# A change to a kernel

A Trainium2 kernel in raw Bass for eight cores. Each change is traced through the code before it is run; then its result is given, and at the end why.

## The inputs

From the reference program:

~~~python
D_MODEL = 2048
BATCH = 8
SEQ = 2048
DEPTH = 1
N_META = 16
POOL_WIDTH = D_MODEL // 2
POOL_WINDOWS = (2, 4, 8, 16)
N_POOL_GROUPS = len(POOL_WINDOWS)
POOL_GROUP_DIM = POOL_WIDTH // N_POOL_GROUPS
CONV_WIDTH = D_MODEL // 2
CONV_KERNEL = 31
D_FF = 4 * D_MODEL
IN_COLS = POOL_WIDTH + 2 * CONV_WIDTH + 2 * D_MODEL
RMS_EPS = 1e-6
LN_EPS = 1e-5
def setup_inputs(seed: int = 0) -> dict:
    key = jax.random.key(seed)
    ks = jax.random.split(key, 24)
    f32 = jnp.float32
    n = lambda k, shape, s: jax.random.normal(k, shape, f32) * s
    gain = lambda k, shape: 1.0 + 0.05 * jax.random.normal(k, shape, f32)
    return {
        "x": jax.random.normal(ks[0], (BATCH, SEQ, D_MODEL), f32),
        "meta": n(ks[1], (N_META, D_MODEL), 1.0),
        "g_pre_mix": gain(ks[2], (DEPTH, D_MODEL)),
        "w_in": n(ks[3], (DEPTH, D_MODEL, IN_COLS), D_MODEL ** -0.5),
        "w_pool_grp": n(ks[4], (DEPTH, N_POOL_GROUPS, POOL_GROUP_DIM, POOL_GROUP_DIM), POOL_GROUP_DIM ** -0.5),
        "pool_scale": gain(ks[5], (DEPTH, POOL_WIDTH)),
        "w_pool_out": n(ks[6], (DEPTH, POOL_WIDTH, D_MODEL), POOL_WIDTH ** -0.5),
        "w_dw": n(ks[7], (DEPTH, CONV_KERNEL, CONV_WIDTH), CONV_KERNEL ** -0.5),
        "b_dw": n(ks[8], (DEPTH, CONV_WIDTH), 0.02),
        "conv_ln_g": gain(ks[9], (DEPTH, CONV_WIDTH)),
        "conv_ln_b": n(ks[10], (DEPTH, CONV_WIDTH), 0.02),
        "w_conv_out": n(ks[11], (DEPTH, CONV_WIDTH, D_MODEL), CONV_WIDTH ** -0.5),
        "w_o": n(ks[12], (DEPTH, D_MODEL, D_MODEL), D_MODEL ** -0.5),
        "g_post_mix": gain(ks[13], (DEPTH, D_MODEL)),
        "g_pre_mlp": gain(ks[14], (DEPTH, D_MODEL)),
        "w_up": n(ks[15], (DEPTH, D_MODEL, D_FF), D_MODEL ** -0.5),
        "w_down": n(ks[16], (DEPTH, D_FF, D_MODEL), D_FF ** -0.5),
        "g_post_mlp": gain(ks[17], (DEPTH, D_MODEL)),
    }
~~~

## The kernel

This version passes the check below. Parts that the changes do not touch are left out, as marked.

~~~python
import contextlib
import itertools
import numpy as np
import concourse.bass as bass
import concourse.mybir as mybir
from concourse.bass_utils import run_bass_kernel_spmd
F32 = mybir.dt.float32
BF16 = mybir.dt.bfloat16
F16 = mybir.dt.float16
AF = mybir.ActivationFunctionType
ALU = mybir.AluOpType
AX = mybir.AxisListType
# ... lines 13 to 17 left out
TP = 1024
NPASS = SEQ // TP
# ... lines 20 to 37 left out
    def at(self, sem, *step):
        if self.strict:
            return self.value[(sem,) + step]
        return self.value.get((sem,) + step, 1)
# ... lines 42 to 44 left out
    def wait_ge(self, sem, n):
        return self
# ... lines 47 to 50 left out
def build_program():
# ... lines 52 to 72 left out
        return nc.alloc_sbuf_tensor_at(f"{name}_{cnt[0]}", list(shape), dt, offset=off).ap()
    ptr = [SB_BASE]
    def room(nbytes):
        at = ptr[0]
        ptr[0] += (nbytes + 31) // 32 * 32
        return at
    cst = sb(room(344 * 4), [128, 344], F32, "cst")
    wdw = cst[:, 0:248]
    gpm, gpl, gqm, gql = (cst[:, 248 + 16 * i:264 + 16 * i] for i in range(4))
    psc, bdw, lng, lnb = (cst[:, 312 + 8 * i:320 + 8 * i] for i in range(4))
    ones_f = sb(room(512), [128, 128], F32, "ones")
    eps = sb(room(12), [128, 3], F32, "eps")
    halo_z = sb(room(480), [128, 8, 15], F32, "haloz")
    halo_a = sb(room(480), [128, 8, 30], BF16, "haloa")
    wgrp = sb(room(4096), [128, 4, 2, 256], BF16, "wgrp")
    R0 = room(4 * 8192)
    U0 = room(32768)
    F0 = room(65536)
    H0 = room(32768)
    A0 = room(8 * 1056 * 2)
    P0 = room(16384)
    S0 = room(22528)
    SLOT_AT = [R0 + 8192 * i for i in range(4)] + [A0, A0 + 8192, P0, P0 + 8192]
    slots = [sb(SLOT_AT[i], [128, 4096], BF16, f"slot{i}") for i in range(8)]
    slots_up = [sb(SLOT_AT[i], [128, 16, 256], F16, f"slotup{i}") for i in range(4)]
    U = sb(U0, [128, 2, 16, 512], BF16, "u")
    raw = sb(A0, [128, 16, 512], BF16, "raw")
    un = sb(U0, [128, 2, 16, 512], F16, "un")
    sm1, sm2, sm4 = (sb(A0 + 8192 * i, [128, 8, 512], F16, f"sm{i}") for i in range(3))
    wsum = [sb(at, [128, 3, 8, 128], F16, "wsum") for at in (A0 + 24576, S0 + 4096)]
    F = sb(F0, [128, 2, 16, 512], F32, "f")
    zx = [sb(F0 + 4160 * i, [128, 1040], F32, f"zx{i}") for i in range(4)]
    gsa = [sb(F0 + 32768 * h, [128, 16, 512], BF16, f"gsa{h}") for h in range(2)]
    gsb = [sb(F0 + 32768 * h + 16384, [128, 16, 512], BF16, f"gsb{h}") for h in range(2)]
    hid = sb(H0, [128, 16, TP], BF16, "hid")
    cc = sb(H0, [128, 8, TP], F32, "cc")
    pB = [[sb(H0 + 4096 * j + 2048 * h, [128, 512], BF16, f"pB{j}_{h}") for j in range(8)] for h in range(2)]
    hsq = sb(H0, [128, 8, 512], F32, "hsq")
    vst = sb(H0 + 16384, [128, 2, TP], F32, "vst")
    sgst = sb(H0 + 24576, [128, 2, TP], F32, "sgst")
    aa = sb(A0, [128, 8, 1056], BF16, "aa")
    pA = sb(P0, [128, 8, TP], BF16, "pA")
    def piece(i, name):
        return sb(S0 + 2048 * i, [128, 512], F32, name)
    acs, acq = piece(0, "acs"), piece(1, "acq")
    csq = [piece(2 + i, f"csq{i}") for i in range(2)]
    sa = [[sb(U0 + 16384 * (1 - h) + 2048 * i, [128, 512], F32, f"sa{h}{i}") for i in range(8)] for h in range(2)]
    idle = piece(4, "idle")
    tb = [piece(6 + i, f"tb{i}") for i in range(2)]
    pt = [sb(S0 + 8192 + 4160 * i, [128, 1040], F32, f"pt{i}") for i in range(2)]
    accY, accH, r_o = piece(8, "accY"), piece(9, "accH"), piece(10, "ro")
    e4 = [piece(i, f"e4{i}") for i in range(2)]
    r_h = [piece(i, f"rh{i}") for i in range(2)]
    snap = [piece(i, f"snap{i}") for i in (5, 6, 7)] + [sb(A0 + 30720, [128, 512], F32, "snapx")] + [
        piece(i, f"snap{i}") for i in (0, 1)]
    hqs = [piece(2 + i, f"hqs{i}") for i in range(3)]
    NRS = 3
    rs = [piece(5 + i, f"rs{i}") for i in range(NRS)]
    x_r = [accY, accH]
    n_r = [r_o, piece(9, "rn1")]
    i_r = [r_o, piece(7, "ri1")]
    xsq0 = [accY, accH]
    metaT = sb(S0 + 2048, [128, 16, 16], F32, "metaT")
    msq = sb(S0 + 3072, [128, 16, 16], F32, "msq")
    vm = sb(S0, [128, 8, 16], F32, "vm")
    sgm = sb(S0 + 512, [128, 8, 16], F32, "sgm")
    uTm = sb(S0 + 1024, [128, 16, 16], BF16, "uTm")
    mss = sb(S0 + 1536, [128, 16], F32, "mss")
    mrt = sb(S0 + 1600, [128, 16], F32, "mrt")
    rowA = [cc[:, i, 0:512] for i in range(8)]
    rowB = [sb(H0 + 16384 + 2048 * i, [128, 512], F32, f"rowB{i}") for i in range(8)]
    rowX = [piece(2 + i, f"rowX{i}") for i in range(3)]
    rowV = [piece(2 + i, f"rowV{i}") for i in range(6)]
    rowU = sb(U0, [128, 16, 512], F32, "rowU")
    banks = [nc.alloc_psum_tensor(f"pb{i}", [128, 512], F32).ap() for i in range(8)]
    GATES = [(kind, t) for t in range(8) for kind in ("ga", "gb") if (kind, t) not in (("gb", 1), ("gb", 2))]
    FRONT = [("v", 0), ("g", 0), ("z", 0), ("z", 1), ("gb", 1), ("gb", 2), ("v", 1), ("g", 1), ("z", 2), ("z", 3), ("v", 2),
             ("g", 2), ("v", 3), ("g", 3)] + GATES
    FULL, LATE = (0, 1, 2, 3, 4, 5), (6, 7)
    IN_AT = {"z": 0, "v": 4, "g": 8, "ga": 12, "gb": 20}
# ... lines 153 to 159 stand in the diff
    def add_tile(name, src, slot):
        i = len(tiles)
        tile_to.append(slots_up[slot].rearrange("p k c -> p (k c)") if name[0] == "up" and name[2] > 0 else slots[slot])
        tile_no[name] = i
        tiles.append(src)
        slot_of.append(slot)
        slot_before.append(users[slot][-1] if users[slot] else None)
        users[slot].append(i)
        slot_use.append(len(users[slot]))
    after_conv, after_pool, after_sums = {}, {}, {}
    HALVED = [w_po_d[i] for i in range(4)] + [w_co_d[i] for i in range(4)] + [w_o_d[i] for i in range(8)]
    for s in range(NPASS):
        ahead = [((kind, s, t), w_in_d[IN_AT[kind] + t]) for kind, t in FRONT]
        for h in range(2):
            for og in range(4):
                ahead += [(("po", s, h, og), w_half_d[og]), (("co", s, h, og), w_half_d[4 + og])]
            if h == 0:
                ahead += [(("wo", s, 0, t), w_half_d[8 + t]) for t in range(8)]
        ring = itertools.cycle(range(4))
        for i, (name, src) in enumerate(ahead):
            add_tile(name, src, i + 2 if s == 0 and i in (4, 5) else next(ring))
        for t in range(8):
            add_tile(("wo", s, 1, t), w_half_d[8 + t], t)
        for q in range(4):
            for t in range(8):
                add_tile(("up", s, q, t), w_up_d[q * 8 + t], t if q == 0 else t % 4)
            for t in range(8):
# ... lines 187 to 193 stand in the diff
            after_pool[tile_no["wo", s, 1, t]] = s
    def cols(s, h):
        return slice(s * TP + h * 512, s * TP + h * 512 + 512)
    def groups(s):
        if s + 1 < NPASS:
            return [(0, 0, 512), (1, 0, 512)]
        return [(0, 0, 512), (1, 0, 256), (1, 256, 256)]
    LAST = NPASS - 1
    T = Counts()
    BK = {}
    with contextlib.ExitStack() as es:
        def semaphore(name):
            return es.enter_context(nc.semaphore("s_" + name))
        mm_done, act_done, dve_done = semaphore("mm_done"), semaphore("act_done"), semaphore("dve_done")
        tile_in = [semaphore(f"tile{i}") for i in range(8)]
        x0_in = [semaphore(f"x0_{i}") for i in range(8)]
        x1_in = [semaphore(f"x1_{i}") for i in range(4)]
        rowA_in = [semaphore(f"rowA{i}") for i in range(8)]
        rowB_in = [semaphore(f"rowB{i}") for i in range(8)]
        rowX_in = [semaphore(f"rowX{i}") for i in range(3)]
        rowV_in = [semaphore(f"rowV{i}") for i in range(6)]
        rowU_in = [semaphore(f"rowU{i}") for i in range(4)]
        h_kept = [semaphore(f"h_kept{i}") for i in range(2)]
        out_kept = [semaphore(f"out_kept{i}") for i in range(2)]
        halved = semaphore("halved")
        cst_in, meta_in, wgrp_in = (semaphore(n) for n in ("cst_in", "meta_in", "wgrp_in"))
        block = es.enter_context(nc.Block())
        def bank_of(*step):
            return banks[BK.get(step, 0)]
        def rowX_no(s, h, k):
            return (s - 1) * 32 + h * 16 + k
        def rowV_no(kind, s, h, k):
            return ((s - 1) * 64 if kind == "U" else s * 64 + 32) + h * 16 + k
        def tensor(e):
            ring = [0]
            freed = [None] * 8
            def take(i, step, by):
                if freed[i] is not None:
                    who, st = freed[i]
                    e.wait_ge(act_done if who == "act" else dve_done, T.at(who, *st))
                freed[i] = (by, step)
                BK[step] = i
                return banks[i]
            def next_bank(step, by):
                i = ring[0] % 6
                ring[0] += 1
                return take(i, step, by)
            def arrive(name):
                i = tile_no[name]
                e.wait_ge(tile_in[slot_of[i]], 16 * slot_use[i])
                return slots[slot_of[i]]
            def leave(name):
                T.value[("mm", "tile", tile_no[name])] = T.now["mm"]
            def group(step, by, w, n, c0, nk, rhs, pace=None, cols_n=512):
                bk = next_bank(step, by)
                for k in range(nk):
                    if pace is not None:
                        pace(k)
                    inst = e.matmul(bk[:, 0:cols_n], lhsT=w[:, k * n + c0:k * n + c0 + 128], rhs=rhs(k), start=(k == 0),
                                    stop=(k == nk - 1))
                inst.then_inc(mm_done, T.up("mm", *step))
            def raw_tile(kind, h, w):
                steps = [(kind, 0, oc, h) for oc in range(2)]
                bks = [next_bank(step, "act" if h == 1 and kind != "z" else "dve") for step in steps]
                for k in range(16):
                    if kind == "v" and h == 1:
                        e.wait_ge(dve_done, T.at("dve", "ux", h, k))
                    elif kind == "v":
                        e.wait_ge(act_done, T.at("act", "ux", h, k))
                    for oc in range(2):
                        inst = e.matmul(bks[oc], lhsT=w[:, k * 256 + oc * 128:k * 256 + oc * 128 + 128], rhs=raw[:, k, :],
                                        start=(k == 0), stop=(k == 15))
                        if k == 15:
                            inst.then_inc(mm_done, T.up("mm", *steps[oc]))
            def meta_group(kind, j, w, c0, i):
                step = ("m" + kind, j)
                bk = take(6 + i, step, "act")
                for k in range(16):
                    inst = e.matmul(bk[:, 0:16], lhsT=w[:, k * 256 + c0:k * 256 + c0 + 128], rhs=uTm[:, k, :],
                                    start=(k == 0), stop=(k == 15))
                inst.then_inc(mm_done, T.up("mm", *step))
            def ones_sum(step, acc, by, bk=6, n=512, c0=0):
                b = take(bk, step, by)
                e.matmul(b[:, c0:c0 + n], lhsT=ones_f, rhs=acc, start=True, stop=True).then_inc(
                    mm_done, T.up("mm", *step))
# ... lines 279 to 284 left out
            def in_tile(kind, s, t, w, halves):
                for h in halves:
                    for oc in range(2):
                        group((kind, s, 2 * t + oc, h), "act", w, 256, oc * 128, 16, lambda k: U[:, h, k, :], u_pace(s, h))
            def in_tile_pairs(kind, s, t, w, n_gate):
                for oc in range(2):
                    for h in range(2):
                        group((kind, s, 2 * t + oc, h), "act", w, 256, oc * 128, 16, lambda k: U[:, h, k, :], u_pace(s, h))
# ... lines 293 to 298 left out
            for s in range(NPASS):
# ... lines 300 to 327 left out
                def group_maps():
                    if s == 0:
                        e.wait_ge(wgrp_in, 16)
                    for g in range(4):
                        e.wait_ge(dve_done, T.at("dve", "dsb", s, 2 * g + 1))
                        for h in range(2):
                            for dj in range(2):
# ... lines 335 to 339 left out
                                inst.then_inc(mm_done, T.up("mm", "grp", s, 2 * g + dj, h))
# ... lines 341 to 372 left out
                def out_tile(h, t):
                    w = arrive(("wo", s, h, t))
                    for oc in range(2):
# ... lines 376 to 378 left out
                        group(("y", s, h, 2 * t + oc), "dve", w, 256, oc * 128, 16, lambda k: U[:, h, k, :], pace)
                    leave(("wo", s, h, t))
                def branches(h):
                    for pr in range(8 + AHEAD):
# ... lines 383 to 387 left out
                        if pr >= AHEAD - 1 and pr - AHEAD + 1 < 8:
                            convolved(h, pr - AHEAD + 1)
# ... lines 390 to 397 left out
                def up_tile(q, t, halves):
                    w = arrive(("up", s, q, t))
                    for oc in range(2):
                        for h in halves:
# ... lines 402 to 404 left out
                            group(("up", s, q, 2 * t + oc, h), "act", w, 256, oc * 128, 16, lambda k: U[:, h, k, :], pace)
# ... lines 406 to 410 left out
                def dn_first(q, steps, w):
                    at = [next_bank(step, "dve") for step, oc, h in steps]
                    for k0, k1 in ((0, 14), (14, 16)):
                        for bk, (step, oc, h) in zip(at, steps):
                            for k in range(k0, k1):
                                e.wait_ge(act_done, T.at("act", "hid", s, q, k, h))
                                inst = e.matmul(bk, lhsT=w[:, k * 256 + oc * 128:k * 256 + oc * 128 + 128],
                                                rhs=hid[:, k, h * 512:(h + 1) * 512], start=(k == 0), stop=(k == 15))
                            if k1 == 16:
                                inst.then_inc(mm_done, T.up("mm", *step))
                def dn_tile(q, t):
                    w = arrive(("dn", s, q, t))
                    if t == 0 and q > 0:
                        dn_first(q, [(("dn", s, q, oc, h), oc, h) for oc in range(2) for h in range(2)], w)
                    else:
                        for oc in range(2):
                            for h in range(2):
                                pace = None
                                if t == 0 and oc == 0:
                                    pace = lambda k: e.wait_ge(dve_done, T.at("dve", "hid", s, q, k, h))
                                group(("dn", s, q, 2 * t + oc, h), "dve", w, 256, oc * 128, 16,
                                      lambda k: hid[:, k, h * 512:(h + 1) * 512], pace)
# ... lines 433 to 436 left out
                    leave(("dn", s, q, t))
                def product(step, by, rhs, w):
# ... lines 439 to 441 left out
                    inst.then_inc(mm_done, T.up("mm", *step))
                def seven(q):
                    for t in range(8):
# ... lines 445 to 456 left out
                        product(("p5", s, q, t), "dve", lambda k: sm1[:, k, :], lambda k: ws[:, 0, k, :])
                        product(("p3", s, q, t), "dve", lambda k: sm4[:, k, :], lambda k: w[:, 8 + k, 128:256])
# ... lines 459 to 475 left out
                for g, (h, c0, n) in enumerate(groups(s)):
                    for t in range(8):
                        w = arrive(("dn", s, 3, t))
                        if t == 0 and g == 0:
                            dn_first(3, [(("dn3", s, g, oc), oc, 0) for oc in range(2)], w)
                        else:
                            for oc in range(2):
                                pace = None
                                if t == 0 and oc == 0 and c0 == 0:
                                    pace = lambda k: e.wait_ge(act_done, T.at("act", "hid", s, 3, k, h))
                                group(("dn3", s, g, 2 * t + oc), "dve", w, 256, oc * 128, 16,
                                      lambda k: hid[:, k, h * 512 + c0:h * 512 + c0 + n], pace, n)
                        leave(("dn", s, 3, t))
# ... lines 489 to 492 left out
            last = len(groups(LAST)) - 1
            h, c0, n = groups(LAST)[last]
            e.wait_ge(dve_done, T.at("dve", "af", LAST, last, 15))
            ones_sum(("NF", LAST, last), (accY, accH)[h][:, c0:c0 + n], "act", 6, n)
        def scalar(e):
            def root(step, dst, n=512, bias=eps[:, 0:1]):
                e.wait_ge(mm_done, T.at("mm", *step))
# ... lines 500 to 525 left out
            def in_evict(kind, s, j, h):
                e.wait_ge(mm_done, T.at("mm", kind, s, j, h))
# ... lines 528 to 558 left out
            def meta_evict(kind, j):
                e.wait_ge(mm_done, T.at("mm", "m" + kind, j))
# ... lines 561 to 589 left out
            for s in range(NPASS):
# ... lines 591 to 595 left out
                def group_evict():
                    for g in range(4):
                        for h in range(2):
                            e.wait_ge(mm_done, T.at("mm", "grp", s, 2 * g + 1, h))
# ... lines 600 to 604 left out
                def raw_copy(kind, held):
                    for j in range(2):
                        e.wait_ge(mm_done, T.at("mm", kind, 0, j, 1))
# ... lines 608 to 676 left out
                def y_evict(h, oc):
                    e.wait_ge(mm_done, T.at("mm", "y", s, h, oc))
# ... lines 679 to 683 left out
                def mlp_in(h, k):
# ... lines 685 to 687 left out
                    e.activation(out=U[:, h, k, :], in_=F[:, h, k, :], func=AF.Copy, scale=gpl[:, k:k + 1]).then_inc(
                        act_done, T.up("act", "u2", s, h, k))
                def h_square(h, k, n):
                    if k == 0:
                        if h == 0:
                            e.wait_ge(mm_done, T.at("mm", "NO", s, 1))
# ... lines 694 to 697 left out
                def relu(q, jj, h, n):
                    e.wait_ge(mm_done, T.at("mm", "up", s, q, jj, h))
# ... lines 700 to 743 left out
                e.wait_ge(dve_done, T.at("dve", "dn", s, 0, 15, 1))
                def relu_square(q, t, oc, h, n):
# ... lines 746 to 750 left out
                    e.activation(out=hid[:, j, h * 512:(h + 1) * 512], in_=snap[n % 6], func=AF.Square).then_inc(
                        act_done, T.up("act", "hid", s, q, j, h))
                    T.value[("act", "snap", s, n)] = T.now["act"]
                for q in range(1, 4):
                    for t in range(8):
                        n = ((q - 1) * 8 + t) * 4
                        e.wait_ge(mm_done, T.at("mm", "p1", s, q, t))
# ... lines 758 to 777 left out
                for g, (h, c0, w) in enumerate(groups(s)):
                    for oc in range(16):
# ... lines 780 to 783 left out
                        if s == LAST:
# ... lines 785 to 789 left out
            last = len(groups(LAST)) - 1
            h, c0, w = groups(LAST)[last]
            root(("NF", LAST, last), e4[h][:, c0:c0 + w], w)
        def vector(e):
# ... lines 794 to 804 left out
            def raw_u(k):
                e.wait_ge(x1_in[k // 4], 16)
                if k == 0:
                    e.wait_ge(mm_done, T.at("mm", "v", 0, 1, 0))
# ... lines 809 to 816 left out
            def scaled(h, k):
                e.scalar_tensor_tensor(out=U[:, h, k, :], in0=F[:, h, k, :], scalar=gpm[:, k:k + 1], in1=i_r[h],
                                       op0=ALU.mult, op1=ALU.mult).then_inc(dve_done, T.up("dve", "u", 0, h, k))
            def raw_evict(kind, h):
                half = slice(h * 512, (h + 1) * 512)
                for j in range(2):
                    e.wait_ge(mm_done, T.at("mm", kind, 0, j, h))
# ... lines 824 to 867 left out
            def tail(s, h, k):
# ... lines 869 to 871 left out
                if k > 0:
                    n = rowV_no("H", s, h, k - 1)
                    e.wait_ge(rowV_in[n % 6], 16 * (n // 6 + 1))
                    e.wait_ge(dve_done, T.at("dve", "fr", s, h, k - 1))
                    add(F[:, h, k - 1, :], F[:, h, k - 1, :], rowV[n % 6], "fin", s, h, k - 1)
            def last_tail(g, i):
                h, c0, w = groups(LAST)[g]
                part = F[:, h, 4 * i:4 * i + 4, c0:c0 + w]
                e.wait_ge(act_done, T.at("act", "fg", LAST, g, 4 * i + 3))
                e.tensor_tensor(out=part, in0=part, in1=e4[h][:, c0:c0 + w].unsqueeze(1).broadcast_to([128, 4, w]),
                                op=ALU.mult).then_inc(dve_done, T.up("dve", "fr", LAST, g, i))
                if c0 == 0:
                    e.wait_ge(rowU_in[i], 16 * (h + 1))
                e.wait_ge(dve_done, T.at("dve", "fr", LAST, g, i))
                add(part, part, rowU[:, 4 * i:4 * i + 4, c0:c0 + w], "fin", LAST, g, i)
            for s in range(NPASS):
# ... lines 888 to 891 left out
                def glu(j):
# ... lines 893 to 897 left out
                    if s == 0 and j == 0:
                        e.wait_ge(mm_done, T.at("mm", "z", 0, 1, 1))
# ... lines 900 to 935 left out
                def pool(j):
                    z = zx[j % 4]
                    if s == 0 and j == 0:
                        e.wait_ge(mm_done, T.at("mm", "tile", tile_no["gb", 0, 2]))
# ... lines 940 to 968 left out
                def ln_stats(h):
                    e.wait_ge(mm_done, T.at("mm", "lnq", s, h))
# ... lines 971 to 987 left out
                def gate_a(h, pr):
                    ring = sa[h]
                    for j in (2 * pr, 2 * pr + 1):
                        e.wait_ge(mm_done, T.at("mm", "ya", s, h, j))
# ... lines 992 to 995 left out
                def gate_b(h, pr):
                    ring = sa[h]
                    for j in (2 * pr, 2 * pr + 1):
                        e.wait_ge(mm_done, T.at("mm", "yb", s, h, j))
# ... lines 1000 to 1003 left out
                    for j in (2 * pr, 2 * pr + 1):
                        e.wait_ge(dve_done, T.at("dve", "yb", s, h, j))
                        add(U[:, h, j, :], tb[j % 2], ring[j % len(ring)], "m", s, h, j)
# ... lines 1007 to 1031 left out
                def square_hid(q, jj, h, n):
                    e.wait_ge(act_done, T.at("act", "up", s, q, jj, h))
                    e.tensor_tensor(out=hid[:, jj, h * 512:(h + 1) * 512], in0=rs[n % NRS], in1=rs[n % NRS],
                                    op=ALU.mult).then_inc(dve_done, T.up("dve", "hid", s, q, jj, h))
# ... lines 1036 to 1079 left out
                for pr in range(AHEAD):
                    gate_a(0, pr)
                for pr in range(8):
                    gate_b(0, pr)
                    if pr + AHEAD < 8:
                        gate_a(0, pr + AHEAD)
# ... lines 1086 to 1107 left out
                for pr in range(AHEAD):
                    gate_a(1, pr)
                inverse(r_o, "NO", s, 0)
                for pr in range(8):
                    gate_b(1, pr)
                    if pr + AHEAD < 8:
                        gate_a(1, pr + AHEAD)
# ... lines 1115 to 1144 left out
                def unit(h, k):
                    if h == 0 and k == 0:
                        e.wait_ge(mm_done, T.at("mm", "up", s, 0, 15, 1))
# ... lines 1148 to 1161 left out
                def w_sum(q, t, i):
                    w, to = slots_up[t % 4], wsum[t % 2]
                    b11, b12, b21, b22 = w[:, 0:8, 0:128], w[:, 0:8, 128:256], w[:, 8:16, 0:128], w[:, 8:16, 128:256]
                    if i == 0:
                        n = tile_no["up", s, q, t]
                        e.wait_ge(tile_in[slot_of[n]], 16 * slot_use[n])
                        if t >= 2:
                            e.wait_ge(mm_done, T.at("mm", "p4", s, q, t - 2))
                        elif q > 1:
                            e.wait_ge(mm_done, T.at("mm", "p4", s, q - 1, t + 6))
# ... lines 1172 to 1176 left out
                def plus(to, a, read, q, t, *step):
                    e.wait_ge(mm_done, T.at("mm", read, s, q, t))
                    add(to, bank_of(read, s, q, t), a, *step)
                def combine(q, t, ahead):
# ... lines 1181 to 1198 left out
                    plus(low, low, "p5", q, t, "low", s, q, t)
                    if n >= 4:
                        e.wait_ge(act_done, T.at("act", "snap", s, n - 3))
                    plus(c22, high, "p5", q, t, "up", s, q, 2 * t + 1, 1)
                    T.value[("dve", "p5", s, q, t)] = T.now.get("dve", 1)
                    if ahead:
                        w_sum(q, t + 1, 3)
                    e.wait_ge(dve_done, T.at("dve", "low", s, q, t))
                    plus(low, low, "p3", q, t, "up", s, q, 2 * t + 1, 0)
                    T.value[("dve", "p3", s, q, t)] = T.now.get("dve", 1)
                    e.wait_ge(dve_done, T.at("dve", "up", s, q, 2 * t + 1, 1))
                    plus(high, high, "p4", q, t, "up", s, q, 2 * t, 1)
                    T.value[("dve", "p4", s, q, t)] = T.now.get("dve", 1)
                for oc in range(16):
                    for k in (2 * oc, 2 * oc + 1):
                        if k < 16:
                            unit(0, k)
                            unit(1, k)
                    for h in range(2):
                        if oc == 0:
                            e.wait_ge(h_kept[h], 16 * (s + 1))
                            e.wait_ge(dve_done, T.at("dve", "r2", s, h))
                        e.wait_ge(mm_done, T.at("mm", "dn", s, 0, oc, h))
                        e.wait_ge(dve_done, T.at("dve", "un", s, h, oc))
                        e.tensor_tensor(out=F[:, h, oc, :], in0=bank_of("dn", s, 0, oc, h), in1=r_2[h],
                                        op=ALU.mult).then_inc(dve_done, T.up("dve", "dn", s, 0, oc, h))
                    if oc == 13:
                        for i in range(4):
                            w_sum(1, 0, i)
                    if oc >= 8:
                        tok_sums(oc - 8)
                for q in range(1, 4):
                    for t in range(8):
                        if q == 1 and t == 0:
                            e.wait_ge(dve_done, T.at("dve", "sm4", s, 7))
                        combine(q, t, t < 7)
                        if q == 2 and t == 1 and s + 1 < NPASS:
                            inverse(n_r[0], "N1", s + 1, 0)
                            inverse(n_r[1], "N1", s + 1, 1)
                    if q < 3:
                        for oc in range(16):
                            if oc == 14:
                                for i in range(4):
                                    w_sum(q + 1, 0, i)
                            for h in range(2):
                                e.wait_ge(mm_done, T.at("mm", "dn", s, q, oc, h))
                                add(F[:, h, oc, :], bank_of("dn", s, q, oc, h), F[:, h, oc, :], "dn", s, q, oc, h)
                                if q == 1 and s + 1 < NPASS:
                                    i = oc * 2 + h
                                    hh, k = i // 16, i % 16
                                    acc = x_r[hh]
                                    e.wait_ge(act_done, T.at("act", "q1", s + 1, hh, k))
                                    if k == 0:
                                        e.tensor_copy(out=acc, in_=banks[7]).then_inc(
                                            dve_done, T.up("dve", "a1", s + 1, hh, 0))
                                    else:
                                        add(acc, banks[7], acc, "a1", s + 1, hh, k)
                def f_sum(g, oc):
                    h, c0, w = groups(s)[g]
                    acc = (accY, accH)[h][:, c0:c0 + w]
                    e.wait_ge(act_done, T.at("act", "fq", s, g, oc))
                    if oc > 0:
                        e.wait_ge(dve_done, T.at("dve", "af", s, g, oc - 1))
                    if oc == 0:
                        e.tensor_copy(out=acc, in_=bank_of("dn3", s, g, oc)[:, 0:w]).then_inc(
                            dve_done, T.up("dve", "af", s, g, oc))
                    else:
                        add(acc, bank_of("dn3", s, g, oc)[:, 0:w], acc, "af", s, g, oc)
                    T.value[("dve", "dn3", s, g, oc)] = T.now.get("dve", 1)
                def next_u(i):
                    h, k = i // 16, i % 16
                    r = rowV_no("U", s + 1, h, k)
                    e.wait_ge(rowV_in[r % 6], 16 * (r // 6 + 1))
                    e.scalar_tensor_tensor(out=U[:, h, k, :], in0=rowV[r % 6], scalar=gpm[:, k:k + 1],
                                           in1=n_r[h], op0=ALU.mult, op1=ALU.mult).then_inc(
                        dve_done, T.up("dve", "u", s + 1, h, k))
                for g, (h, c0, w) in enumerate(groups(s)):
                    for oc in range(17):
                        if oc < 16:
                            part = F[:, h, oc, c0:c0 + w]
                            e.wait_ge(mm_done, T.at("mm", "dn3", s, g, oc))
# ... lines 1280 to 1288 stand in the diff
                        if g > 0 and s < LAST and oc >= 3:
                            tail(s, 0, oc - 3)
                        if g > 0 and s == LAST and oc in (4, 7, 10, 13):
                            last_tail(g - 1, (oc - 4) // 3)
                if s < LAST:
                    for k in range(14, 17):
                        tail(s, 0, k)
            last = len(groups(LAST)) - 1
            h, c0, w = groups(LAST)[last]
            inverse(e4[h][:, c0:c0 + w], "NF", LAST, last)
            for i in range(4):
                last_tail(last, i)
        def gpsimd(e):
            for i, src in enumerate(tiles):
                if i == 0:
                    e.wait_ge(x0_in[4], 16)
                if i == 5:
                    e.dma_start(out=wgrp.rearrange("p a b c -> p (a b c)"), in_=w_grp_d).then_inc(wgrp_in, 16)
                if i == tile_no["po", 0, 0, 0]:
                    e.wait_ge(halved, 16 * len(HALVED))
                if slot_before[i] is not None:
                    e.wait_ge(mm_done, T.at("mm", "tile", slot_before[i]))
                if i in after_conv:
                    for j in (4, 5, 6, 7):
                        e.wait_ge(dve_done, T.at("dve", "tap", after_conv[i], j, 1, KCONV - 1))
# ... lines 1314 to 1320 stand in the diff
        def sync(e):
            e.dma_start(out=cst, in_=cst_d).then_inc(cst_in, 16)
            for g in range(8):
                e.dma_start(out=F[:, 0, 2 * g:2 * g + 2, :],
                            in_=x_d[2 * g:2 * g + 2].rearrange("k p t -> p k t")[:, :, cols(0, 0)]).then_inc(x0_in[g], 16)
            e.dma_start(out=metaT.rearrange("p k t -> p (k t)"), in_=meta_d).then_inc(meta_in, 16)
            e.wait_ge(tile_in[6], 16)
            for g in range(4):
                e.dma_start(out=F[:, 1, 4 * g:4 * g + 4, :],
                            in_=x_d[4 * g:4 * g + 4].rearrange("k p t -> p k t")[:, :, cols(0, 1)]).then_inc(x1_in[g], 16)
            def keep_out(s, h, g):
                e.wait_ge(dve_done, T.at("dve", "fin", s, h, 4 * g + 3))
                e.dma_start(out=out_d[4 * g:4 * g + 4].rearrange("k p t -> p k t")[:, :, cols(s, h)],
                            in_=F[:, h, 4 * g:4 * g + 4, :]).then_inc(out_kept[h], 16)
            def row_x(s, h, k):
                n = rowX_no(s, h, k)
                if n >= 3:
                    e.wait_ge(act_done, T.at("act", "q1", s, (n - 3) % 32 // 16, (n - 3) % 16))
                e.dma_start(out=rowX[n % 3], in_=x_d[k][:, cols(s, h)]).then_inc(rowX_in[n % 3], 16)
            def row_v(kind, s, h, k):
                n = rowV_no(kind, s, h, k)
                if n >= 6:
                    p, at = (n - 6) // 64, (n - 6) % 64
                    if at < 32:
                        e.wait_ge(dve_done, T.at("dve", "u", p + 1, at // 16, at % 16))
                    else:
                        e.wait_ge(dve_done, T.at("dve", "fin", p, at % 32 // 16, at % 16))
                src = x_d if kind == "U" else h_d
                e.dma_start(out=rowV[n % 6], in_=src[k][:, cols(s, h)]).then_inc(rowV_in[n % 6], 16)
            for s in range(NPASS):
                e.wait_ge(mm_done, T.at("mm", "yb", s, 0, 15))
                for k in range(16):
                    if k >= 8:
                        e.wait_ge(dve_done, T.at("dve", "h", s, 0, k - 8))
                    e.dma_start(out=rowA[k % 8], in_=x_d[k][:, cols(s, 0)]).then_inc(rowA_in[k % 8], 16)
                e.wait_ge(mm_done, T.at("mm", "yb", s, 1, 15))
                for k in range(16):
                    if k < 8:
                        e.wait_ge(dve_done, T.at("dve", "h", s, 0, 12 + k // 2))
                    else:
                        e.wait_ge(dve_done, T.at("dve", "h", s, 1, k - 8))
                    e.dma_start(out=rowB[k % 8], in_=x_d[k][:, cols(s, 1)]).then_inc(rowB_in[k % 8], 16)
                e.dma_start(out=h_d.rearrange("k p t -> p k t")[:, :, cols(s, 0)], in_=F[:, 0, :, :]).then_inc(
                    h_kept[0], 16)
                e.wait_ge(dve_done, T.at("dve", "h", s, 1, 15))
                e.dma_start(out=h_d.rearrange("k p t -> p k t")[:, :, cols(s, 1)], in_=F[:, 1, :, :]).then_inc(
                    h_kept[1], 16)
                if s < LAST:
                    e.wait_ge(mm_done, T.at("mm", "p4", s, 1, 7))
                    for h in range(2):
                        for k in range(16):
                            row_x(s + 1, h, k)
                    e.wait_ge(act_done, T.at("act", "hid", s, 3, 14, 1))
                    for h in range(2):
                        for k in range(16):
                            row_v("U", s + 1, h, k)
                    for h in range(2):
                        for k in range(16):
                            row_v("H", s, h, k)
                            if k % 4 == 3 and k > 3:
                                keep_out(s, h, k // 4 - 1)
                        keep_out(s, h, 3)
            e.wait_ge(mm_done, T.at("mm", "p4", LAST, 3, 7))
            def last_rows(h, i):
                e.dma_start(out=rowU[:, 4 * i:4 * i + 4, :],
                            in_=h_d[4 * i:4 * i + 4].rearrange("k p t -> p k t")[:, :, cols(LAST, h)]).then_inc(
                    rowU_in[i], 16)
            for i in range(4):
                last_rows(0, i)
            for g, (h, c0, w) in enumerate(groups(LAST)):
                for i in range(4):
                    e.wait_ge(dve_done, T.at("dve", "fin", LAST, g, i))
                    at = LAST * TP + h * 512 + c0
                    e.dma_start(out=out_d[4 * i:4 * i + 4].rearrange("k p t -> p k t")[:, :, at:at + w],
                                in_=F[:, h, 4 * i:4 * i + 4, c0:c0 + w]).then_inc(out_kept[h], 16)
                    if h == 0:
                        last_rows(1, i)
            e.wait_ge(out_kept[0], 64 * NPASS)
            e.wait_ge(out_kept[1], 64 * NPASS + 64)
        for _ in range(2):
# ... lines 1401 to 1448 left out
~~~

## The check

Each version is built for the chip and then run in the instruction-level simulator with its race detector on. The run must end, and the outputs must be finite and agree with the reference within bounds. A version can fail by a data race, a semaphore race, a deadlock, NaN or inf, wrong values, a read of memory that it has not written, or a refusal by the build. The simulator fills memory that was never written with NaN and refuses most reads of bytes that still belong to an earlier tile.

## Change 1, to the kernel above

~~~diff
--- before.py
+++ after.py
@@ -153,7 +153,7 @@
     RAW, NEXT = FRONT[:3], FRONT[3:6]
     SUMS_AT, ROOT_AT = (15, 2), (15, 3)
     SQUARES_AT = {(3, 3): (0, 1), (8, 3): (2, 3), (12, 0): (4, 5), (15, 0): (6, 7)}
-    AHEAD = 3
+    AHEAD, LAG = 3, 4
     tiles, tile_no, slot_of, slot_use, slot_before = [], {}, [], [], []
     users = [[] for _ in range(8)]
     tile_to = []
@@ -187,7 +187,7 @@
                 add_tile(("dn", s, q, t), w_dn_d[q * 8 + t], t if q == 3 else t % 4)
             if q == 3:
                 for t in range(4, 8):
-                    after_sums[tile_no["dn", s, 3, t]] = s
+                    after_sums[tile_no["dn", s, 3, t]] = s, t
         for t in (4, 5):
             after_conv[tile_no["wo", s, 1, t]] = s
         for t in (6, 7):
@@ -1280,9 +1280,10 @@
                             add(part, bank_of("dn3", s, g, oc)[:, 0:w], part, "dn3", s, g, oc, "sum")
                         if oc > 0:
                             f_sum(g, oc - 1)
-                        if g == 0 and s < LAST and oc < 16:
-                            next_u(2 * oc)
-                            next_u(2 * oc + 1)
+                        if s < LAST and (oc >= LAG if g == 0 else oc < LAG - 1):
+                            i = oc - LAG + 17 * g
+                            next_u(2 * i)
+                            next_u(2 * i + 1)
                         if g > 0 and oc == 2:
                             h0, d0, w0 = groups(s)[g - 1]
                             inverse(e4[h0][:, d0:d0 + w0], "NF", s, g - 1)
@@ -1314,7 +1315,13 @@
                 if i in after_pool:
                     e.wait_ge(mm_done, T.at("mm", "ya", after_pool[i], 1, 15))
                 if i in after_sums:
-                    e.wait_ge(act_done, T.at("act", "hid", after_sums[i], 3, 14, 1))
+                    s, t = after_sums[i]
+                    e.wait_ge(mm_done, T.at("mm", "p3" if t == 6 else "p5", s, 3, 7))
+                    if t == 7:
+                        e.wait_ge(act_done, T.at("act", "hid", s, 3, 14, 0))
+                    if t == 5 and s < LAST:
+                        for r in range(rowV_no("U", s + 1, 0, 0), rowV_no("U", s + 1, 0, 6)):
+                            e.wait_ge(rowV_in[r % 6], 16 * (r // 6 + 1))
                 e.dma_start(out=tile_to[i], in_=src).then_inc(tile_in[slot_of[i]], 16)
                 if 8 <= i < 8 + len(HALVED):
                     e.dma_start(out=w_half_d[i - 8], in_=HALVED[i - 8]).then_inc(halved, 16)
~~~

### Trace

1. The diff, hunk by hunk.
   - `AHEAD, LAG = 3, 4`: a new constant for the schedule.
   - `after_sums[...] = s, t`: the value becomes a pair for tiles `("dn", s, 3, 4..7)`, in slots 4 to 7.
   - Vector, final loop: `next_u` moves from group 0, oc 0..15, to group 0 from oc 4 and group 1 for oc 0..2. It touches `U`, `rowV`, `n_r` and `rowV_in`.
   - Gpsimd: the single wait on the last `hid` becomes waits on `p5` or `p3`, `hid` 14,0 for t=7, and six `rowV_in` waits for t=5.

2. `add_tile` is unchanged, and only gpsimd reads `after_sums`. The unpacking `s, t = after_sums[i]` matches the stored pair. `t == 7` and `t == 5` are reached only inside `if i in after_sums`.

3. Bytes under slots 4 to 7, counted from A0. P0 is at 16896 and S0 at 33280.
   - Slot 4 is 0..8192, the same bytes as `sm1`.
   - Slot 5 is 8192..16384, the same bytes as `sm2`.
   - Slot 6 is 16896..25088. It covers part of `sm4` (16384..24576) and 512 bytes of `wsum[0]` (24576..30720).
   - Slot 7 is 25088..33280. It covers most of `wsum[0]` and all of `snapx` (30720..32768), which is `snap[3]`.

4. Are `sm1` and `sm4` still being read when slots 4 and 6 load? The printed products read `sm1` in `p5` and `sm4` in `p3`, and t=4 waits for `p5` of q=3, t=7 while t=6 waits for `p3`. The Trainium skill on TensorE states that matmuls start and complete in program order, so each count also covers all earlier matmuls. `wsum[0]` serves even t, so its last use is t=6, before the `p5` of t=7. The reader of `sm2` is in left-out lines. `combine` has already built `high` when it adds `p5`, which fits `sm2`'s product coming earlier, but that is not shown outright.

5. Does `hid` 14,0 cover `snapx` for slot 7? The last trip has n = (2*8+7)*4 = 92, so its four buffers are indices 2, 3, 4, 5 and `snapx` serves n=93. Which quadrant uses 93 is decided in the left-out part of `combine` and of `scalar`. The printed wait on `snap` n-3 before `c22` fits `c22` using n+3, but does not say whether 93 holds the (14,0) result or `low`. This stays open, and the verdict does not rest on it.

6. Can the t=5 wait deadlock? For s=0, r runs 0..5 and each wait is `rowV_in[r] >= 16`. Sync issues those rows after `hid` 3,14,1, with no `n >= 6` wait. That `hid` needs only the `up` q=3 tiles, which gpsimd issued before any `dn` q=3 tile. Row 6 bumps `rowV_in[0]` only after `dve u` of row 0, itself after the first 16, so the value 16 is always met by the first load. No cycle appears here.

7. Coverage of `next_u`. In group 0, oc=4 gives i=0 (rows 0, 1), oc=10 gives i=6 (rows 12, 13) and oc=16 gives i=12 (rows 24, 25). In group 1, i = oc - 4 + 17, so oc=0, 1, 2 give i = 13, 14, 15, rows 26..31. All 32 rows are covered once. The first `tail(s, 0, 0)` comes at oc=3, after all of them, and sync loads the H rows after the U rows. Row order closes.

8. Operands of the moved reads. `next_u` reads `rowV[r % 6]`, `gpm` and `n_r[h]` with h = i // 16, so rows 26..31 use `n_r[1]`. The definitions are `n_r = [r_o, piece(9, "rn1")]` and `accY, accH, r_o = piece(8, "accY"), piece(9, "accH"), piece(10, "ro")`. `n_r[1]` and `accH` are therefore the same 2048 bytes at S0+18432. `inverse(n_r[1], "N1", s + 1, 1)` fills them at q=2, t=1.

9. Who else writes piece 9 during group 1? In `f_sum(g, oc)`, `acc = (accY, accH)[h][:, c0:c0 + w]`. For s=0, `groups(0)` is [(0,0,512), (1,0,512)], so group 1 has h=1 and acc is the whole of `accH`. In group 0, acc is `accY`, piece 8, which is harmless. Before the change all `next_u` calls ended in group 0, ahead of the first write to `accH`. That separation is gone.

10. Group 1 by hand.
    - oc=0: no `f_sum`. `next_u(26)` and `next_u(27)` read valid `n_r[1]`.
    - oc=1: the text order is `if oc > 0: f_sum(g, oc - 1)` and then the `next_u` block. `f_sum(1, 0)` runs `e.tensor_copy(out=acc, in_=bank_of("dn3", s, g, oc)[:, 0:w])` over piece 9. `next_u(28)` and `next_u(29)` then take `in1=n_r[1]` from it.
    - oc=2: `f_sum(1, 1)` adds into piece 9, then `next_u(30)` and `next_u(31)` read it.

    Rows 28..31 are `U[:, 1, 12..15, :]` of pass 1.

11. Does a wait order the copy with that read? `next_u` waits only on `rowV_in[28 % 6]`. Sync issues row 28 after `dve u` of row 22, a count reached before `f_sum(1, 0)`, so that wait says nothing of the `af` count. The copy's increment, `("af", 0, 1, 0)`, is first waited on by `f_sum(1, 1)` at oc=2, after `next_u(28)` and `next_u(29)`. The Trainium skill on VectorE says that a same-engine read after write needs a semaphore and can return stale bytes. The kernel itself puts such a wait between successive `f_sum` calls. The write of piece 9 and the read by `next_u(28)` are unordered.

12. The values, should the read land late: `accH` holds a partial sum of squares instead of an inverse norm, so four k slices of pass 1's second half are scaled wrongly and feed its projections. The numbers stay finite, so this is the wrong-values consequence behind the race. Reading stale bytes instead would happen to give the old norm.

13. Weighing. The piece 9 clash occurs on every schedule at s=0, group 1, oc=1. The race detector should report the unordered write and read there, before any output is compared. Wrong values come second, since the overwrite is in program order too. The `snapx` question of step 5 would also be a race if it failed. The waits for slots 4 and 6 and the `rowV_in` waits look sound. The forecast is a data race on the bytes shared by `accH` and `rn1`.

Verdict before the run: it fails with a data race (chance of passing: 3 in 100).

### Result

The version read memory that it had not written, or went out of bounds.

~~~text
RuntimeError: Attempt to read data for sbuf tensor rn1_103_145 (id: 108) accessed memory that's potentially conflicting with
  - accH_85_127 (line 73, 
~~~

## Trying a fix

Steps 8 to 11 found it: `rn1_103_145` (id 108) is `n_r[1]`, and `accH_85_127` owns the same piece 9 once `f_sum(1, 0)` has copied into it. The message is cut after line 73, the allocation. Every `next_u` must precede that copy, which `LAG = 2` gives.

~~~diff
--- before.py
+++ after.py
@@ -154,5 +154,5 @@
     SUMS_AT, ROOT_AT = (15, 2), (15, 3)
     SQUARES_AT = {(3, 3): (0, 1), (8, 3): (2, 3), (12, 0): (4, 5), (15, 0): (6, 7)}
-    AHEAD, LAG = 3, 4
+    AHEAD, LAG = 3, 2
     tiles, tile_no, slot_of, slot_use, slot_before = [], {}, [], [], []
     users = [[] for _ in range(8)]
~~~

Group 0 now handles i = 0 to 14 at oc 2 to 16, and group 1 handles only i = 15 at oc 0, before `f_sum(1, 0)` at oc 1. That covers all 32 rows once, with no read of `n_r[1]` after the copy. No wait is added or taken out, and the number of increments stays. The remaining risk is `snapx` under slot 7: if buffer 93 is not finished by `hid` 14,0, a fault hidden until now would show. The left-out lines decide that. Chance of passing: 77 in 100.

The patched version failed with a data race.

~~~text
RaceCondition: Single-core race (core 0)
WRITE(accH_85_127) without proper synchronization with prior op READ(rn1_103_145) which is DVE instruction #1324, but this WRITE is only synchronized with DVE instructions through #1322.
Prior Instruction I-22461 : DVE TensorScalarPtr out=[dt.bfloat16@u_19_61_set+15872:[[16384, 128], [1, 512]]] in=[dt.float32@rowV1_124_166_set:[[512, 128], [1, 512]], dt.float32@cst_1_43_set+263:[[344, 128], [1, 1]], dt.float32@rn1_103_145_set:[[512, 128], [1, 512]]] op0=AluOpType.mult reverse0=False op1=AluOpType.mult reverse1=False apply_transpose=False is_tensor_scalar_addr=False is_scalar_tensor_tensor=True is_tensor_tensor_scan=False negate_second_output=False  update:S[s_dve_done]++1
Current Instruction I-22465 : DVE TensorCopy out=[dt.float32@accH_85_127_set:[[512, 128], [1, 512]]] in=[dt.float32@pb2_set:[[512, 128], [1, 512]]]  update:S[s_dve_done]++1
~~~

### A second try, on top of the first

The first fault is gone, but the patch fell short: it set the right text order without a wait. `u_19_61_set+15872` is 31 blocks of 512, so the read, DVE instruction #1324, is `next_u(31)`, which takes `rn1_103_145` as `in1` at group 1, oc 0. The write is `f_sum(1, 0)` at oc 1, the `tensor_copy` into `accH_85_127` over the same bytes. Its waits reach only #1322, likely the oc 0 sum add that the `fq` count follows, while `next_u(30)` and `next_u(31)` come after that add. Before the change the last `next_u` preceded the add, so the same count covered it. The repair can make the copy wait for the count of row 31. A wait in the `oc == 0` branch does so and keeps the lag. The other printed `f_sum` writes come after this copy.

~~~diff
--- before.py
+++ after.py
@@ -1261,4 +1261,6 @@
                         e.wait_ge(dve_done, T.at("dve", "af", s, g, oc - 1))
                     if oc == 0:
+                        if g > 0 and s < LAST:
+                            e.wait_ge(dve_done, T.at("dve", "u", s + 1, 1, 15))
                         e.tensor_copy(out=acc, in_=bank_of("dn3", s, g, oc)[:, 0:w]).then_inc(
                             dve_done, T.up("dve", "af", s, g, oc))
~~~

The count of `next_u(31)` also covers `next_u(30)` and every earlier read of `n_r[1]`, so the copy is ordered after all of them. The wait names a step already issued on the same engine, so it cannot deadlock, and it changes no count. Pass 1 is excluded because it has no `next_u`. The open risk is still `snapx` under slot 7, since whether the load there is covered depends on left-out lines. Chance of passing: 83 in 100.

The patched version passed the check.

The run confirms that `LAG = 2` with the wait passes; the patched version was not run on a chip. It cures both faults. Group 1 keeps only rows 30 and 31 of the six that the change moved there. `LAG = 1` would keep none, and the last `next_u` would again precede the oc 0 add. Not all "other printed `f_sum` writes come after this copy": those of group 0 come before it, into `accY`.

## Why change 1 failed

The deciding rule is in the check above: most reads of bytes that still belong to an earlier tile are refused, and this one was. Before the change no `next_u` followed a write to `accH` in group 1. A chip would be harmed (not run): `f_sum(1, 1)` waits for `af` of oc 0, so by `next_u(30)` the inverse norm has certainly been overwritten. Rows 30 and 31 of `U` get wrong values.

The second run adds the reverse rule. The race detector can want a wait or an explicit drain between a read and a later write of the same bytes, on one engine too; program order did not count for these two VectorE instructions.

The trace in hindsight. Step 13 went wrong: "The race detector should report the unordered write and read there, before any output is compared." Steps 8 to 10 had two names on one piece, with the write earlier in program order. The trace never tested that against the stated refusal of a read of bytes that belong to an earlier tile. A wait on `af` would only have ordered the read after the overwrite, so ownership was the firmer fault. Step 12 repeats the slip by calling the wrong values a consequence "behind the race"; they follow from the overwrite itself.

Step 9 named the lost separation as text order alone and did not ask which count ordered the reads of `rn1` before the copy. The second run shows that text order was not enough.

The open question of step 5 about `snapx` is not a failure in the simulator: the patched version keeps those gpsimd waits. The offsets, the row numbers and n = 92 recount correctly.

To carry over. When a change moves reads closer to, or past, a write of another name on the same bytes, ask whether the write comes first in program order. If it does, expect this simulator to refuse most such reads as another tensor's data; a wait would only order the read after the overwrite. If the read comes first, look for the wait that orders the write after it, on the same engine too.
